# SBUF placement of the attention weight buffers for the second layer

A Trainium2 kernel in raw Bass, reviewed for correctness before it was run.

## The reference

~~~python
import math
import jax, jax.numpy as jnp
from jax import lax
import numpy as np
D_MODEL = 1024
BATCH = 1
SEQ = 256
DEPTH = 2
DEC_BATCH = 1
DEC_SEQ = 64
PAST_LEN = 128
CHUNK = 64
Q_BLOCK = 128
HEAD_DIM = 64
MIX_WIDTH = D_MODEL
H_MEM = 4
MEM_WIDTH = H_MEM * HEAD_DIM
SELF_WIDTH = MIX_WIDTH - MEM_WIDTH
H_A = SELF_WIDTH // (2 * HEAD_DIM)
H_B = SELF_WIDTH // HEAD_DIM
N_MEM = 256
N_BUCKETS = 32
REL_MAX_DIST = 128
D_FF = ((8 * D_MODEL // 3 + 127) // 128) * 128
N_A = DEPTH // 2
N_B = DEPTH - N_A
EPS = 1e-6
NEG_INF = -1e30
SCALE = HEAD_DIM ** -0.5
kernel_name = 'yoco_diff_fox_streaming_step'
def rms_norm(x, g):
    xf = x.astype(jnp.float32)
    y = xf * lax.rsqrt(jnp.mean(xf * xf, axis=-1, keepdims=True) + EPS)
    return (y * g.astype(jnp.float32)).astype(x.dtype)
def macaron_half(x, g, w_in, w_out):
    a, b = jnp.split(rms_norm(x, g) @ w_in, 2, axis=-1)
    return x + 0.5 * ((jax.nn.silu(a) * b) @ w_out)
def t5_bucket(rel):
    nb = N_BUCKETS // 2
    n = -rel
    ret = jnp.where(n < 0, nb, 0).astype(jnp.int32)
    n = jnp.abs(n)
    max_exact = nb // 2
    nf = jnp.maximum(n, 1).astype(jnp.float32)
    large = max_exact + (jnp.log(nf / max_exact) / math.log(REL_MAX_DIST / max_exact)
                         * (nb - max_exact)).astype(jnp.int32)
    large = jnp.minimum(large, nb - 1)
    return ret + jnp.where(n < max_exact, n, large)
def rel_bias(qpos, kpos, table):
    buckets = t5_bucket(kpos[None, :] - qpos[:, None])
    return jnp.transpose(table[buckets], (2, 0, 1)).astype(jnp.float32)
def block_sweep(core, qs):
    B, S = qs[0].shape[:2]
    nblk = S // Q_BLOCK
    blocks = tuple(jnp.moveaxis(a.reshape((B, nblk, Q_BLOCK) + a.shape[2:]), 1, 0) for a in qs)
    def body(args):
        qp = args[0] * Q_BLOCK + jnp.arange(Q_BLOCK, dtype=jnp.int32)
        return core(qp, *args[1:])
    out = lax.map(body, (jnp.arange(nblk, dtype=jnp.int32),) + blocks)
    return jnp.moveaxis(out, 0, 1).reshape((B, S) + out.shape[3:])
def run_attention(core, qs, is_prompt):
    if is_prompt:
        return block_sweep(core, qs)
    qpos = PAST_LEN + jnp.arange(qs[0].shape[1], dtype=jnp.int32)
    return core(qpos, *qs)
def memory_kv(mem, g_mem, w_mkv, g_km):
    B, M, _ = mem.shape
    km, vm = jnp.split(rms_norm(mem, g_mem) @ w_mkv, 2, axis=-1)
    km = rms_norm(km.reshape(B, M, H_MEM, HEAD_DIM), g_km)
    return km, vm.reshape(B, M, H_MEM, HEAD_DIM)
def memory_attn(qm, km, vm):
    s = jnp.einsum('bqhd,bmhd->bhqm', qm, km).astype(jnp.float32) * SCALE
    p = jax.nn.softmax(s, axis=-1)
    return jnp.einsum('bhqm,bmhd->bqhd', p.astype(vm.dtype), vm)
def shared_kv(x, g_kv, w_kv, b_f, g_kb):
    B, S, _ = x.shape
    kb, vb, fl = jnp.split(rms_norm(x, g_kv) @ w_kv, [SELF_WIDTH, 2 * SELF_WIDTH], axis=-1)
    kb = rms_norm(kb.reshape(B, S, H_B, HEAD_DIM), g_kb)
    vb = vb.reshape(B, S, H_B, HEAD_DIM)
    logf = jax.nn.log_sigmoid((fl + b_f).astype(jnp.float32))
    return kb, vb, logf
def diff_layer(x, k_past, v_past, km, vm, p, rel_table, lam_init, is_prompt):
    x = macaron_half(x, p['g_ffn1'], p['w_ffn1_in'], p['w_ffn1_out'])
    B, S, _ = x.shape
    hn = rms_norm(x, p['g_attn'])
    q, k, v, qm = jnp.split(hn @ p['w_in'], [SELF_WIDTH, 2 * SELF_WIDTH, 3 * SELF_WIDTH], axis=-1)
    q = rms_norm(q.reshape(B, S, H_A, 2, HEAD_DIM), p['g_q'])
    k = rms_norm(k.reshape(B, S, H_A, 2, HEAD_DIM), p['g_k'])
    v = v.reshape(B, S, H_A, 2 * HEAD_DIM)
    qm = rms_norm(qm.reshape(B, S, H_MEM, HEAD_DIM), p['g_qm'])
    if is_prompt:
        k_all, v_all = k, v
    else:
        k_all = jnp.concatenate([k_past.astype(k.dtype), k], axis=1)
        v_all = jnp.concatenate([v_past.astype(v.dtype), v], axis=1)
    kpos = jnp.arange(k_all.shape[1], dtype=jnp.int32)
    f32 = jnp.float32
    lam = (jnp.exp(jnp.sum(p['lam_q1'].astype(f32) * p['lam_k1'].astype(f32)))
           - jnp.exp(jnp.sum(p['lam_q2'].astype(f32) * p['lam_k2'].astype(f32))) + lam_init)
    def core(qp, qb):
        visible = (kpos[None, :] // CHUNK) <= (qp[:, None] // CHUNK)
        bias = jnp.where(visible[None], rel_bias(qp, kpos, rel_table), NEG_INF)
        s = jnp.einsum('bqhcd,bkhcd->bchqk', qb, k_all).astype(f32) * SCALE + bias
        pm = jax.nn.softmax(s, axis=-1)
        w = pm[:, 0] - lam * pm[:, 1]
        return jnp.einsum('bhqk,bkhe->bqhe', w.astype(v_all.dtype), v_all)
    o = run_attention(core, (q,), is_prompt)
    o = rms_norm(o, p['g_sub']) * (1.0 - lam_init)
    om = memory_attn(qm, km, vm)
    mix = jnp.concatenate([o.reshape(B, S, SELF_WIDTH), om.reshape(B, S, MEM_WIDTH)], axis=-1)
    x = x + mix @ p['w_out']
    x = macaron_half(x, p['g_ffn2'], p['w_ffn2_in'], p['w_ffn2_out'])
    return x, k, v
def fox_layer(x, kb, vb, cb, km, vm, p, is_prompt):
    x = macaron_half(x, p['g_ffn1'], p['w_ffn1_in'], p['w_ffn1_out'])
    B, S, _ = x.shape
    hn = rms_norm(x, p['g_attn'])
    qb, qm = jnp.split(hn @ p['w_in'], [SELF_WIDTH], axis=-1)
    qb = rms_norm(qb.reshape(B, S, H_B, HEAD_DIM), p['g_q'])
    qm = rms_norm(qm.reshape(B, S, H_MEM, HEAD_DIM), p['g_qm'])
    cq = cb[:, cb.shape[1] - S:]
    kpos = jnp.arange(kb.shape[1], dtype=jnp.int32)
    ck = jnp.moveaxis(cb, 2, 1)[..., None, :]
    def core(qp, qblk, cqblk):
        s = jnp.einsum('bqhd,bkhd->bhqk', qblk, kb).astype(jnp.float32) * SCALE
        decay = jnp.moveaxis(cqblk, 2, 1)[..., :, None] - ck
        visible = kpos[None, :] <= qp[:, None]
        pm = jax.nn.softmax(jnp.where(visible, s + decay, NEG_INF), axis=-1)
        return jnp.einsum('bhqk,bkhd->bqhd', pm.astype(vb.dtype), vb)
    o = run_attention(core, (qb, cq), is_prompt)
    om = memory_attn(qm, km, vm)
    mix = jnp.concatenate([o.reshape(B, S, SELF_WIDTH), om.reshape(B, S, MEM_WIDTH)], axis=-1)
    x = x + mix @ p['w_out']
    x = macaron_half(x, p['g_ffn2'], p['w_ffn2_in'], p['w_ffn2_out'])
    return x
def setup_inputs(seed: int = 0) -> dict:
    key = jax.random.key(seed)
    keys = jax.random.split(key, 48)
    cnt = [0]
    def nrm(shape, scale=1.0):
        k = keys[cnt[0]]
        cnt[0] += 1
        return scale * jax.random.normal(k, shape, jnp.float32)
    def gain(shape):
        return 1.0 + 0.01 * nrm(shape)
    d = D_MODEL
    return {
        'x_prompt': nrm((BATCH, SEQ, d)),
        'x_sample': nrm((DEC_BATCH, DEC_SEQ, d)),
        'mem_prompt': nrm((BATCH, N_MEM, d)),
        'cache_a_k': nrm((N_A, DEC_BATCH, PAST_LEN, H_A, 2, HEAD_DIM)),
        'cache_a_v': nrm((N_A, DEC_BATCH, PAST_LEN, H_A, 2 * HEAD_DIM)),
        'cache_b_k': nrm((DEC_BATCH, PAST_LEN, H_B, HEAD_DIM)),
        'cache_b_v': nrm((DEC_BATCH, PAST_LEN, H_B, HEAD_DIM)),
        'cache_b_logf': jax.nn.log_sigmoid(3.0 + nrm((DEC_BATCH, PAST_LEN, H_B))),
        'cache_mem_k': nrm((DEPTH, DEC_BATCH, N_MEM, H_MEM, HEAD_DIM)),
        'cache_mem_v': nrm((DEPTH, DEC_BATCH, N_MEM, H_MEM, HEAD_DIM)),
        'rel_table': nrm((N_BUCKETS, H_A), 0.5),
        'g_ffn1': gain((DEPTH, d)),
        'w_ffn1_in': nrm((DEPTH, d, 2 * D_FF), d ** -0.5),
        'w_ffn1_out': nrm((DEPTH, D_FF, d), D_FF ** -0.5),
        'g_attn': gain((DEPTH, d)),
        'g_ffn2': gain((DEPTH, d)),
        'w_ffn2_in': nrm((DEPTH, d, 2 * D_FF), d ** -0.5),
        'w_ffn2_out': nrm((DEPTH, D_FF, d), D_FF ** -0.5),
        'w_out': nrm((DEPTH, MIX_WIDTH, d), MIX_WIDTH ** -0.5),
        'g_mem': gain((DEPTH, d)),
        'w_mkv': nrm((DEPTH, d, 2 * MEM_WIDTH), d ** -0.5),
        'g_qm': gain((DEPTH, HEAD_DIM)),
        'g_km': gain((DEPTH, HEAD_DIM)),
        'w_in_a': nrm((N_A, d, 3 * SELF_WIDTH + MEM_WIDTH), d ** -0.5),
        'g_qa': gain((N_A, HEAD_DIM)),
        'g_ka': gain((N_A, HEAD_DIM)),
        'lam_q1': nrm((N_A, HEAD_DIM), 0.1),
        'lam_k1': nrm((N_A, HEAD_DIM), 0.1),
        'lam_q2': nrm((N_A, HEAD_DIM), 0.1),
        'lam_k2': nrm((N_A, HEAD_DIM), 0.1),
        'g_sub': gain((N_A, 2 * HEAD_DIM)),
        'w_in_b': nrm((N_B, d, SELF_WIDTH + MEM_WIDTH), d ** -0.5),
        'g_qb': gain((N_B, HEAD_DIM)),
        'g_kv': gain((d,)),
        'w_kv': nrm((d, 2 * SELF_WIDTH + H_B), d ** -0.5),
        'b_f': 3.0 + 0.5 * nrm((H_B,)),
        'g_kb': gain((HEAD_DIM,)),
    }
def reference(x_prompt, x_sample, mem_prompt, cache_a_k, cache_a_v, cache_b_k, cache_b_v,
              cache_b_logf, cache_mem_k, cache_mem_v, rel_table, g_ffn1, w_ffn1_in, w_ffn1_out,
              g_attn, g_ffn2, w_ffn2_in, w_ffn2_out, w_out, g_mem, w_mkv, g_qm, g_km,
              w_in_a, g_qa, g_ka, lam_q1, lam_k1, lam_q2, lam_k2, g_sub, w_in_b, g_qb,
              g_kv, w_kv, b_f, g_kb):
    y_p, y_s = x_prompt, x_sample
    ak_p, av_p, ak_s, av_s, mk_p, mv_p = [], [], [], [], [], []
    for l in range(DEPTH):
        common = {'g_ffn1': g_ffn1[l], 'w_ffn1_in': w_ffn1_in[l], 'w_ffn1_out': w_ffn1_out[l],
                  'g_attn': g_attn[l], 'g_ffn2': g_ffn2[l], 'w_ffn2_in': w_ffn2_in[l],
                  'w_ffn2_out': w_ffn2_out[l], 'w_out': w_out[l], 'g_qm': g_qm[l]}
        km_p, vm_p = memory_kv(mem_prompt, g_mem[l], w_mkv[l], g_km[l])
        mk_p.append(km_p)
        mv_p.append(vm_p)
        km_s, vm_s = cache_mem_k[l], cache_mem_v[l]
        if l < N_A:
            p = dict(common, w_in=w_in_a[l], g_q=g_qa[l], g_k=g_ka[l], lam_q1=lam_q1[l],
                     lam_k1=lam_k1[l], lam_q2=lam_q2[l], lam_k2=lam_k2[l], g_sub=g_sub[l])
            lam_init = 0.8 - 0.6 * math.exp(-0.3 * l)
            y_p, k_new, v_new = diff_layer(y_p, None, None, km_p, vm_p, p, rel_table, lam_init, True)
            ak_p.append(k_new)
            av_p.append(v_new)
            y_s, k_new, v_new = diff_layer(y_s, cache_a_k[l], cache_a_v[l], km_s, vm_s, p,
                                           rel_table, lam_init, False)
            ak_s.append(k_new)
            av_s.append(v_new)
            if l == N_A - 1:
                kb_p, vb_p, lf_p = shared_kv(y_p, g_kv, w_kv, b_f, g_kb)
                kb_s, vb_s, lf_s = shared_kv(y_s, g_kv, w_kv, b_f, g_kb)
                cb_p = jnp.cumsum(lf_p, axis=1)
                kb_all_s = jnp.concatenate([cache_b_k.astype(kb_s.dtype), kb_s], axis=1)
                vb_all_s = jnp.concatenate([cache_b_v.astype(vb_s.dtype), vb_s], axis=1)
                cb_s = jnp.cumsum(jnp.concatenate([cache_b_logf.astype(jnp.float32), lf_s], axis=1), axis=1)
        else:
            b = l - N_A
            p = dict(common, w_in=w_in_b[b], g_q=g_qb[b])
            y_p = fox_layer(y_p, kb_p, vb_p, cb_p, km_p, vm_p, p, True)
            y_s = fox_layer(y_s, kb_all_s, vb_all_s, cb_s, km_s, vm_s, p, False)
    return (y_p, y_s, jnp.stack(ak_p), jnp.stack(av_p), kb_p, vb_p, lf_p, jnp.stack(mk_p), jnp.stack(mv_p),
            jnp.stack(ak_s), jnp.stack(av_s), kb_s, vb_s, lf_s)
_drawn_inputs = setup_inputs
def setup_inputs(seed=0):
    import zlib
    import numpy as np
    out = dict(_drawn_inputs(seed))
    spreads = {}
    factors = {'cache_b_logf': 200.0,
     'g_ffn1': 8.0,
     'g_attn': 5.048,
     'g_ffn2': 22.618,
     'g_mem': 16.114,
     'g_qm': 8.0,
     'g_km': 21.119,
     'g_qa': 8.0,
     'g_ka': 5.738,
     'g_sub': 64.0,
     'g_qb': 64.0,
     'g_kv': 77.867,
     'g_kb': 30.518,
     'cache_b_k': 36.323,
     'cache_b_v': 49.075,
     'lam_q2': 3.848,
     'b_f': 5.47}
    for name, (base, spread) in spreads.items():
        noise = np.random.default_rng([zlib.crc32(name.encode()), seed]).standard_normal(out[name].shape)
        drawn = base * np.exp(spread * noise) if base else spread * noise
        out[name] = __import__('jax').numpy.asarray(drawn.astype(out[name].dtype))
    for name, factor in factors.items():
        out[name] = (out[name] * factor).astype(out[name].dtype)
    return out
~~~

## The kernel before

This version passed the check below.

Parts that the change does not touch are left out, as marked.

~~~python
import math
from contextlib import ExitStack
import concourse.bass as bass
import numpy as np
from concourse import mybir
F32 = mybir.dt.float32
F32R = mybir.dt.float32r
ALU = mybir.AluOpType
ACT = mybir.ActivationFunctionType
AX = mybir.AxisListType
P = 128
D = 1024
KD = D // P
D_FF = 2816
KF = D_FF // P
ROWS_P, ROWS_S, PAST, N_MEM = 256, 64, 128, 256
R = ROWS_P + ROWS_S
HD = 64
H_A, H_B, H_MEM = 6, 12, 4
N_BUCKETS = 32
EPS = 1e-6
SCALE = HD ** -0.5
NEG = -1e30
LAM_INIT = 0.8 - 0.6 * math.exp(-0.3 * 0)
BLK = KD * 256
BLK_OUT = (KF // 2) * P
NREL = ROWS_P + P - 1
GAIN = {n: KD * i for i, n in enumerate(
    ["mem0", "mem1", "ffn1_0", "attn_0", "ffn2_0", "kv", "ffn1_1", "attn_1", "ffn2_1"])}
HGAIN = {n: 9 * KD + i for i, n in enumerate(
    ["qa", "ka", "qm0", "qm1", "km0", "km1", "qb", "kb", "sub"])}
NGAIN = 9 * KD + 9
STAGES = [("in0", 11, 44, KD), ("mkv0", 1, 4, KD), ("mkv1", 1, 4, KD), ("out0", 8, 8, 0), ("pa", 5, 20, KD), ("wo0", 2, 8, 0),
          ("in1", 11, 44, KD), ("out1", 8, 8, 0), ("kv", 3, 12, KD),
          ("in2", 11, 44, KD), ("out2", 8, 8, 0), ("pb", 2, 8, KD), ("wo1", 2, 8, 0),
          ("in3", 11, 44, KD), ("out3", 8, 8, 0)]
PAIR0, TILE0, XN0 = {}, {}, {}
_n = _t = _x = 0
for _name, _pairs, _tiles, _xs in STAGES:
    PAIR0[_name], TILE0[_name], XN0[_name] = _n, _t, _x
    _n, _t, _x = _n + _pairs, _t + _tiles, _x + _xs
NEXT = {a[0]: b[0] for a, b in zip(STAGES, STAGES[1:])}
KIND = {"mkv": BLK, "in": BLK, "out": BLK_OUT, "pa": BLK, "pb": BLK, "wo": BLK, "kv": BLK}
def block_size(stage):
    return KIND[stage.rstrip("0123456789")]
NORM = {"in0": 0, "mkv0": 1, "pa": 2, "in1": 3, "kv": 4, "pb": 5, "in3": 6}
HNORM = {"mkv0": (0, 2, 0), "mkv1": (1, 2, 2), "pa_k": (2, 6, 4), "pa_q": (3, 6, 10), "pa_m": (4, 2, 16),
         "sub": (5, 6, 18), "kv": (6, 6, 24), "pb_m": (7, 2, 30), "pb_q": (8, 6, 32)}
IN_MS = ("pa_q", "pb_m")
HEAD_FREE = {"mkv0": 0, "mkv1": 1, "pa_k": 2, "pa_q": 2, "pa_m": 3, "sub": 5, "kv": 6, "pb_m": 7, "pb_q": 7}
AUX0 = {"mkv0": 0}
AUX0["mkv1"] = AUX0["mkv0"] + 2
AUX0["pa_q"] = AUX0["mkv1"] + 2
AUX0["pa_v"] = AUX0["pa_q"] + 4
AUX0["pa_q4"] = AUX0["pa_v"] + 5
AUX0["pa_m"] = AUX0["pa_q4"] + 2
AUX0["kv"] = AUX0["pa_m"] + 2
AUX0["dec"] = AUX0["kv"] + 1 + 6 + 1
ROWS = {"mkv0": (0, 2, N_MEM), "mkv1": (1, 2, N_MEM), "pa_k": (2, 6, R), "kv": (3, 6, R)}
SCALED = {"mkv0": 0, "mkv1": 2, "pa_k": 4, "kv": 10}
AUX0["pb_m"] = AUX0["dec"] + 2
WF = KD * HD + HD
def offsets(sizes):
    at, table = 0, {}
    for name, n in sizes:
        table[name] = (at, n)
        at += n
    return table, at
EARLY_AT, EARLY = offsets([("gain", NGAIN), ("ones_d", 1), ("eps", 1), ("ident", P)])
SELECT_AT, SELECT = offsets([("selq", 14 + P), ("selo", 15 + P), ("spread", 8 * P)])
LATE_AT, LATE = offsets([("causal", 256), ("zero", 1), ("bf", H_B), ("clf", H_B)])
CHUNKED = [(0, 0, 0, 0, 64), (1, 0, 64, 128, 128), (2, 0, 192, 256, 192), (3, 1, 0, 512, 256), (4, 1, 256, 768, 192)]
def attention_units(layer):
    heads, memory = [], []
    for t in range(6):
        if layer == 0:
            heads.append(dict(kind="diff", tile=t, q=[t] * 5, segs=CHUNKED,
                              turn=[(0, 0, 0), (128, 1, 64), (256, 2, 128), (384, 2, 256),
                                    (512, 3, 192), (640, 3, 320), (768, 4, 384), (896, 4, 448)]))
            continue
        heads.append(dict(kind="fox", tile=t, q=[t] * 5, segs=CHUNKED,
                          turn=[(0, 0, 0), (128, 0, 128), (256, 0, 256), (384, 1, 0),
                                (512, 0, 384), (640, 1, 128), (768, 1, 256), (896, 1, 384)],
                          turned=(512, 512)))
    memory.append(dict(kind="mem_s", tile=6, q=[6, 7], segs=[(4, 0, 0, 0, 256), (4, 1, 0, 512, 256)],
                       turn=[(0, 0, 0), (128, 1, 0), (512, 0, 128), (640, 1, 128)], turned=(256, 256)))
    for t in (6, 7):
        memory.append(dict(kind="mem", tile=t, q=[t] * 4,
                           segs=[(c, c // 2, 256 * (c % 2), 256 * c, 256) for c in range(4)],
                           turn=[(0, 0, 0), (128, 1, 0), (256, 0, 128), (384, 1, 128),
                                 (512, 0, 256), (640, 1, 256), (768, 0, 384), (896, 1, 384)],
                           turned=(512, 512)))
    return memory + heads if layer else heads + memory
START = [(0, 1), (1, 2), (2, 4), (4, 6), (6, 8)]
LAST = len(START) - 1
HALF_AT = {3: 0, 4: 1}
ROW_BANK = [4, 5, 2, 3, 4, 5]
STORED = {"in1": 16 * 6, "in2": 16 * 7}
UNITS = [attention_units(0), attention_units(1)]
NU = len(UNITS[0])
EW = 1024
DEC = 832
DEC_HI = 640
def encoder_kernel(nc, a):
    ctx = ExitStack()
    with ctx:
        def sb(name, shape, dt=F32, where=ctx):
            return where.enter_context(nc.sbuf_tensor(name, shape, dt))
        def sem(name):
            return ctx.enter_context(nc.semaphore(name))
        raw = [sb(f"raw{s}", [P, BLK]) for s in range(2)]
        whi = [sb(f"whi{s}", [P, BLK], F32R) for s in range(2)]
        wlo = [sb(f"wlo{s}", [P, BLK], F32R) for s in range(2)]
        x = sb("x", [P, KD, R])
        with ExitStack() as region:
            ew12 = sb("ew12", [P, 2, EW], F32, region)
            sb("between", [P, EW], F32, region)
        xhi = sb("xhi", [P, KD, R], F32R)
        xlo = sb("xlo", [P, KD, R], F32R)
        with ExitStack() as region:
            hhi = sb("hhi", [P, KF, R], F32R, region)
            hlo = sb("hlo", [P, KF, R], F32R, region)
        with ExitStack() as region:
            wfs = sb("wfs", [P, WF], F32R, region)
        with ExitStack() as region:
            sb("below", [P, 14 * R], F32, region)
            dec = sb("dec", [P, DEC], F32R, region)
        qk = sb("qk", [P, 14, R])
        vT = sb("vT", [P, 6, R])
        mixhi = sb("mixhi", [P, KD, R], F32R)
        mixlo = sb("mixlo", [P, KD, R], F32R)
        with ExitStack() as region:
            sb("beneath", [P, 8 * R], F32, region)
            memt = sb("memt", [P, KD, N_MEM], F32, region)
        with ExitStack() as region:
            sb("lower", [P, 8 * R], F32, region)
            late_rows = sb("late_rows", [P, 6 * R], F32, region)
        with ExitStack() as region:
            sb("under", [P, 4 * 640], F32, region)
        with ExitStack() as region:
            ew_late = sb("ew_late", [P, 3, EW], F32, region)
        qz = sb("qz", [P, 8, 5, P])
        rt0, rt1, rt2 = sb("rt0", [P, R]), sb("rt1", [P, R]), sb("rt2", [P, R])
        with ExitStack() as region:
            turns = sb("turns", [P, DEC + DEC_HI], F32R, region)
        with ExitStack() as region:
            gate = sb("gate", [P, 2, R], F32, region)
            silu = sb("silu", [P, 2, R], F32, region)
            up = sb("up", [P, 2, R], F32, region)
            hid = sb("hid", [P, 2, R], F32, region)
            lz = sb("lz", [P, 3, H_B], F32, region)
            lt = sb("lt", [P, 6, 3, H_B], F32, region)
            sq = sb("sq", [P, 2, R], F32, region)
            wf = sb("wf", [P, WF], F32, region)
        pt = sb("pt", [P, 2, EW])
        ew0 = sb("ew0", [P, EW])
        dg = sb("dg", [P, 2, 5, HD])
        idd = sb("idd", [P, HD])
        early_rows = pt[:].rearrange("p a b -> p (a b)")
        hsq = sb("hsq", [P, R])
        ew = [ew0[:], ew12[:, 0], ew12[:, 1]]
        def weights_at(u):
            return ew[u % 3] if u < NU else ew_late[:, u % 3]
        hsq_hi = sb("hsq_hi", [P, 2, R], F32R)
        hsq_lo = sb("hsq_lo", [P, 2, R], F32R)
        with ExitStack() as region:
            memhi = sb("memhi", [P, KD, N_MEM], F32R, region)
            memlo = sb("memlo", [P, KD, N_MEM], F32R, region)
        with ExitStack() as region:
            bias8 = sb("bias8", [P, H_A, 256], F32, region)
        kbT = sb("kbT", [P, 6, R])
        vrow = sb("vrow", [P, 3, 768])
        with ExitStack() as region:
            sq8 = sb("sq8", [P, KD, R], F32, region)
        with ExitStack() as region:
            vmT = sb("vmT", [P, 4, N_MEM], F32, region)
        ckT = sb("ckT", [P, 6, PAST])
        cv = sb("cv", [P, 768])
        kmT = sb("kmT", [P, 2, 2, N_MEM])
        with ExitStack() as region:
            hot = sb("hot", [N_BUCKETS, NREL + 1], F32, region)
            table = sb("table", [N_BUCKETS, H_A], F32, region)
            trel = sb("trel", [H_A, NREL + 1], F32, region)
            lamv = sb("lamv", [P, 4, HD], F32, region)
            lamt = sb("lamt", [P, 2, HD], F32, region)
        vm = sb("vm", [P, 2, 2, N_MEM])
        cmk = sb("cmk", [P, 2, N_MEM])
        cmv = sb("cmv", [P, 2, N_MEM])
        ssum = sb("ssum", [P, R])
        r = sb("r", [P, R])
        rs = sb("rs", [P, R], F32R)
        early = sb("early", [P, EARLY])
        select = sb("select", [P, SELECT], F32R)
        late = sb("late", [P, LATE])
        gsub = sb("gsub", [P, 1])
        lam = sb("lam", [P, 4])
        nb = sb("nb", [P, 2, 5])
        sm = sb("sm", [P, 2, 5])
        rc = sb("rc", [P, 2, 5])
        lf = sb("lf", [P, 3, H_B])
        lf8 = sb("lf8", [P, 4, H_B])
        lf8_hi = sb("lf8_hi", [P, 3 * H_B + P], F32R)
        lf8_lo = sb("lf8_lo", [P, 3 * H_B + P], F32R)
        zT = qk[0:H_B, 13, :]
        rows_out = nc.dram_tensor("rows_out", [4, 12, R], F32, kind="Internal").ap()
        scratch = nc.dram_tensor("bias_scratch", [64, H_A, NREL + 1], F32, kind="Internal").ap()
        banks = [ctx.enter_context(nc.psum_tensor(f"bank{i}", [P, 512], F32)) for i in range(6)]
        aux = [banks[4], banks[5]]
        OB = ctx.enter_context(nc.psum_tensor("outs", [P, 1024], F32))
        MS, HS = OB[:, 0:512], OB[:, 512:1024]
        def part(array, offsets, name):
            o, n = offsets[name]
            return array[:, o:o + n]
        ident, gain, ones_d, epsc = (part(early, EARLY_AT, n) for n in ("ident", "gain", "ones_d", "eps"))
        selq, selo, spread = (part(select, SELECT_AT, n) for n in ("selq", "selo", "spread"))
        causal, zero, bfb, clf = (part(late, LATE_AT, n) for n in ("causal", "zero", "bf", "clf"))
        def out_tile_of(t):
            return qk[:, t if t < 6 else t + 6, :]
        def tile_a(j):
            return qk[:, 6 + j, :] if j < 6 else qk[:, j - 6, :] if j < 12 else vT[:, j - 12, :] if j < 18 else qk[:, j - 6, :]
        def tile_b(j):
            return qk[:, 6 + j, :] if j < 2 else qk[:, j - 2, :]
        def row_tile(hn, j):
            n, tiles, w = ROWS[hn]
            return rows_of(hn)[:, j * w:(j + 1) * w]
        def rows_of(hn):
            n, tiles, w = ROWS[hn]
            if hn == "kv":
                return late_rows[:]
            return early_rows[:, 512 * n:512 * n + tiles * w] if n < 2 else early_rows[:, 0:tiles * w]
        def acc_bank(stage, j):
            if stage == "pb" and j >= 6:
                return MS if j == 6 else banks[5]
            return banks[(TILE0[stage] + j) % 4]
        def pair_of(column):
            return spread[:, column * P:(column + 1) * P]
        landed = [sem(f"landed{s}") for s in range(2)]
        hi_ready = [sem(f"hi_ready{s}") for s in range(2)]
        lo_ready = [sem(f"lo_ready{s}") for s in range(2)]
        half_used = sem("half_used")
        acc_ready = sem("acc_ready")
        acc_free = sem("acc_free")
        xn_hi = sem("xn_hi")
        xn_lo = sem("xn_lo")
        sq_ready = sem("sq_ready")
        ssum_step = sem("ssum_step")
        ms_ready = sem("ms_ready")
        root = sem("root")
        r_ready = sem("r_ready")
        hsq_ready = sem("hsq_ready")
        hsq_raw = sem("hsq_raw")
        hlo_ready = sem("hlo_ready")
        hstat = sem("hstat")
        hr_ready = sem("hr_ready")
        aux_ready = sem("aux_ready")
        aux_free = sem("aux_free")
        silu_out = sem("silu_out")
        hid_ready = sem("hid_ready")
        hh_ready = sem("hh_ready")
        hl_ready = sem("hl_ready")
        s_ready = sem("s_ready")
        s_taken = sem("s_taken")
        exp_done = sem("exp_done")
        rc_ready = sem("rc_ready")
        w_ready = sem("w_ready")
        w_first = sem("w_first")
        pads_clear = sem("pads_clear")
        w_second = sem("w_second")
        pt_ready = sem("pt_ready")
        pt_first = sem("pt_first")
        pt_second = sem("pt_second")
        av_done = sem("av_done")
        o_taken = sem("o_taken")
        mix_hi = sem("mix_hi")
        mix_lo = sem("mix_lo")
        sub_row = sem("sub_row")
        sub_scaled = sem("sub_scaled")
        sub_hi = sem("sub_hi")
        sub_lo = sem("sub_lo")
        sub_rest = sem("sub_rest")
        zeroed = sem("zeroed")
        d_turns = sem("d_turns")
        dec_hi = sem("dec_hi")
        lf_step = sem("lf_step")
        lf_act = sem("lf_act")
        lf_ready = sem("lf_ready")
        wf_hi_ready = sem("wf_hi_ready")
        wf_lo_ready = sem("wf_lo_ready")
        lam_sum = sem("lam_sum")
        lam_exp = sem("lam_exp")
        trel_ready = sem("trel_ready")
        bias_in = sem("bias_in")
        dve_chain = sem("dve_chain")
        d_mem = sem("d_mem")
        d_piece = [sem(f"d_piece{q}") for q in range(LAST)]
        d_piece1 = [sem(f"d_piece1{q}") for q in range(LAST)]
        piece1_hi = sem("piece1_hi")
        ones_there = sem("ones_there")
        d_third = sem("d_third")
        first_half = sem("first_half")
        third_hi = sem("third_hi")
        third_lo = sem("third_lo")
        piece1_lo = sem("piece1_lo")
        piece_hi = sem("piece_hi")
        wo_half = sem("wo_half")
        kv_half = sem("kv_half")
        mkv_half = sem("mkv_half")
        hs_ready = sem("hs_ready")
        hs_free = sem("hs_free")
        wo_half_lo = sem("wo_half_lo")
        piece_lo = sem("piece_lo")
        d_early = sem("d_early")
        d_x = [sem(f"d_x{q}") for q in range(LAST + 1)]
        d_const = sem("d_const")
        d_cache_a = sem("d_cache_a")
        d_cache_b = sem("d_cache_b")
        d_scratch = sem("d_scratch")
        d_bias = sem("d_bias")
        d_out = sem("d_out")
        d_rows_out = sem("d_rows_out")
        d_rows = sem("d_rows")
        k_scaled = sem("k_scaled")
        const_loads = [(select, a["select"]), (late, a["late"]), (hot, a["hot"]), (table, a["table"]),
                       (lamv, a["lamv"])]
        CONST = 16 * len(const_loads)
        weights = {"mkv0": a["w_mkv"][0:2], "mkv1": a["w_mkv"][2:4], "pa": a["w_in_a"], "pb": a["w_in_b"],
                   "kv": a["w_kv"], "wo0": a["w_out"][0:4], "wo1": a["w_out"][4:8],
                   "in0": a["w_ffn1_in"][0:22], "in1": a["w_ffn2_in"][0:22],
                   "in2": a["w_ffn1_in"][22:44], "in3": a["w_ffn2_in"][22:44],
                   "out0": a["w_ffn1_out"][0:16], "out1": a["w_ffn2_out"][0:16],
                   "out2": a["w_ffn1_out"][16:32], "out3": a["w_ffn2_out"][16:32]}
        block = ctx.enter_context(nc.Block())
        @block.sync
        def _(sp):
            def load_pair(stage, i, n):
                size = block_size(stage)
                for s in range(2):
                    if not isinstance(n, int) or n >= 1:
                        sp.wait_ge(lo_ready[s], n)
                    sp.dma_start(raw[s][:, 0:size].unsqueeze(1),
                                 weights[stage][bass.ds(2 * i + s, 1)].rearrange("o p m -> p o m")
                                 ).then_inc(landed[s], 16)
            def load_stage(stage, first=0, end=None):
                end = end or dict((q[0], q[1]) for q in STAGES)[stage]
                if end - first > 1:
                    with sp.Fori(first, end) as i:
                        load_pair(stage, i, PAIR0[stage] + i)
                else:
                    load_pair(stage, first, PAIR0[stage] + first)
            stores = [0]
            def store(dst, src):
                sp.dma_start(dst, src).then_inc(d_out, 16)
                stores[0] += 1
            x_v = a["xT"]
            for q, (k0, k1) in enumerate(START):
                own = slice(256 * k0, 256 * k1)
                sp.dma_start(x[:, k0:k1], x_v[:, k0:k1]).then_inc(d_x[q], 16)
                sp.dma_start(raw[0][:, own], weights["in0"][0][:, own]
                             ).then_inc(d_piece[q] if q < LAST else landed[0], 16)
                if q:
                    sp.dma_start(raw[1][:, own], weights["in0"][1][:, own]
                                 ).then_inc(d_piece1[q] if q < LAST else landed[1], 16)
            sp.wait_ge(piece_lo, 3)
            sp.dma_start(raw[0][:, 0:BLK // 2], weights["in0"][2][:, 0:BLK // 2]).then_inc(d_third, 16)
            sp.wait_ge(lo_ready[0], 1)
            sp.dma_start(raw[0][:, BLK // 2:BLK], weights["in0"][2][:, BLK // 2:BLK]).then_inc(landed[0], 16)
            sp.wait_ge(lo_ready[1], 1)
            sp.dma_start(raw[1][:], weights["in0"][3]).then_inc(landed[1], 16)
            sp.dma_start(memt[:], a["memT"]).then_inc(d_mem, 16)
            load_stage("in0", 2)
            load_stage("mkv0")
# ... lines 372 to 390 left out
            load_stage("in1")
            sp.wait_ge(av_done, NU)
            sp.dma_start(ckT[:], a["cbkT"].rearrange("(k p) r -> p k r", p=P)).then_inc(d_cache_b, 16)
            sp.dma_start(cv[:], a["cbv"]).then_inc(d_cache_b, 16)
# ... lines 395 to 420 left out
        def _(pe):
# ... lines 422 to 513 left out
            def ffn_in(stage, tail=None, stats=None):
# ... lines 515 to 558 left out
                if stage == "in0":
                    first_pieces()
                    body(1, False, lambda j: stats() if j == 3 else None, halves=True)
                    with pe.Fori(1, 5) as i:
                        body(2 * i, False)
                        body(2 * i + 1, False)
# ... lines 565 to 567 left out
                if tail:
                    body(1, False, lambda j: tail(1, j))
                    body(2, False, lambda j: tail(2, j))
                    with pe.Fori(0, 4) as i:
                        body(2 * i + 3, False)
                        body(2 * i + 4, False)
                else:
                    with pe.Fori(0, 5) as i:
                        body(2 * i + 1, False)
                        body(2 * i + 2, False)
            def ffn_out(stage, after=None):
# ... lines 579 to 601 left out
                else:
                    with pe.Fori(1, 4) as i:
                        body(i, False)
            def attention(layer):
                units, u0 = UNITS[layer], NU * layer
                def scores(i):
                    if i >= len(units):
# ... lines 609 to 759 left out
                def run_memory_first():
# ... lines 761 to 775 left out
                    for i in range(2, len(units)):
# ... lines 777 to 781 left out
                        if i == 6:
                            pe.wait_ge(s_taken, 2 * (u0 + NU))
                            pe.wait_ge(hi_ready[0], PAIR0["wo1"] + 1)
                            mix_inputs(1, (6, 7))
# ... lines 786 to 856 left out
            V_CHUNKS = [(0, P), (P, P), (256, 64)]
# ... lines 858 to 979 left out
        def _(act):
# ... lines 981 to 1066 left out
            def ffn_in(stage, after=None):
# ... lines 1068 to 1085 left out
                if after:
                    for i in range(4):
                        body(i, None)
                        after(i)
                with act.Fori(4 if after else 0, 10) as i:
                    body(i, None)
                body(10, block_size(NEXT[stage]))
            def ffn_out(stage, gname, xn, after=None):
# ... lines 1094 to 1118 left out
                else:
                    with act.Fori(0, 3) as i:
                        body(i, None)
                body(3, block_size(NEXT[stage]) if stage in NEXT else 0)
# ... lines 1123 to 1133 left out
            def attention(layer):
                units, u0 = UNITS[layer], NU * layer
                def exps(i, bank):
                    if i >= len(units):
# ... lines 1138 to 1361 left out
        def _(dve):
# ... lines 1363 to 1468 left out
            def ffn_in(stage, after=None, within=None):
# ... lines 1470 to 1498 left out
                if within:
                    for i in range(3):
                        body(i, BLK, lambda j, i=i: within(i, j))
                with dve.Fori(4 if after else 3 if within else 0, 10) as i:
                    body(i, BLK)
                body(10, block_size(NEXT[stage]))
            def ffn_out(stage, gname, xn, after=None):
# ... lines 1506 to 1531 left out
                else:
                    with dve.Fori(0, 3) as i:
                        body(i, None)
                body(3, block_size(NEXT[stage]) if stage in NEXT else 0)
# ... lines 1536 to 1548 left out
            def attention(layer):
                units, u0 = UNITS[layer], NU * layer
                def maxima(i, bank):
                    if i >= len(units):
# ... lines 1553 to 1557 left out
                    for n, (c, b, at, to, keys) in enumerate(unit["segs"]):
# ... lines 1559 to 1561 left out
                        if unit["kind"] == "diff":
                            add = bias8[:, unit["tile"], low:low + keys]
                        elif unit["kind"] == "fox":
                            add = causal[:, low:low + keys]
# ... lines 1566 to 1902 left out
        def _(pool):
# ... lines 1904 to 1933 left out
            def attention(layer):
                units, u0 = UNITS[layer], NU * layer
                def normalise(i):
                    if i >= len(units):
# ... lines 1938 to 2017 left out
            for half in range(2):
                pool.dma_start(bias8[64 * half:64 * half + 64], shifted).then_inc(d_bias, 16)
            add_squares(2, R)
            pool.wait_ge(acc_ready, TILE0["pa"])
# ... lines 2022 to 2038 left out
OUTPUTS = {"o_yT": (D, R), "o_akT": (768, R), "o_avT": (768, R), "o_bkT": (768, R), "o_bvT": (768, R),
           "o_lf": (R, H_B), "o_mkT": (2, 256, N_MEM), "o_mv": (2, N_MEM, 256)}
OUT_NAMES = list(OUTPUTS)
# ... lines 2042 to 2078 left out
def _layout(i):
# ... lines 2080 to 2105 left out
    o["gain"] = np.concatenate([c.reshape(KD, P).T for c in cols] + [np.tile(h, 2)[:, None] for h in heads]
# ... lines 2107 to 2121 left out
def kernel(**inputs):
    import concourse.bacc as bacc
    from concourse.bass_utils import run_bass_kernel_spmd
    nc = bacc.Bacc("TRN2", target_bir_lowering=False, num_devices=1, dynamic_dma_scratch_size=2048)
    arrays = {f"in_{k}": v for k, v in _layout(inputs).items()}
    aps = {k[3:]: nc.dram_tensor(k, v.shape, F32, kind="ExternalInput").ap() for k, v in arrays.items()}
    aps.update({k: nc.dram_tensor(k, s, F32, kind="ExternalOutput").ap() for k, s in OUTPUTS.items()})
# ... lines 2129 to 2145 left out
~~~

## The change

The change removes the dedicated three-buffer `ew_late` array that held the second layer's softmax weights on top of the `qz` storage. The second layer instead reuses the first layer's rotation of `ew0` and `ew12`. The middle slot is redirected to a flat 1024-word view of `bias8`, the relative-position bias that only the first layer's differential heads add. This frees the `qz` area of late weights and keeps the three-deep rotation without new SBUF.

~~~diff
--- before.py
+++ after.py
@@ -136,10 +136,8 @@
             sb("lower", [P, 8 * R], F32, region)
             late_rows = sb("late_rows", [P, 6 * R], F32, region)
         with ExitStack() as region:
             sb("under", [P, 4 * 640], F32, region)
-        with ExitStack() as region:
-            ew_late = sb("ew_late", [P, 3, EW], F32, region)
         qz = sb("qz", [P, 8, 5, P])
         rt0, rt1, rt2 = sb("rt0", [P, R]), sb("rt1", [P, R]), sb("rt2", [P, R])
         with ExitStack() as region:
             turns = sb("turns", [P, DEC + DEC_HI], F32R, region)
@@ -159,16 +157,17 @@
         early_rows = pt[:].rearrange("p a b -> p (a b)")
         hsq = sb("hsq", [P, R])
         ew = [ew0[:], ew12[:, 0], ew12[:, 1]]
         def weights_at(u):
-            return ew[u % 3] if u < NU else ew_late[:, u % 3]
+            return second if u >= NU and u % 3 == 1 else ew[u % 3]
         hsq_hi = sb("hsq_hi", [P, 2, R], F32R)
         hsq_lo = sb("hsq_lo", [P, 2, R], F32R)
         with ExitStack() as region:
             memhi = sb("memhi", [P, KD, N_MEM], F32R, region)
             memlo = sb("memlo", [P, KD, N_MEM], F32R, region)
         with ExitStack() as region:
             bias8 = sb("bias8", [P, H_A, 256], F32, region)
+        second = bias8[:].rearrange("p h c -> p (h c)")[:, 0:EW]
         kbT = sb("kbT", [P, 6, R])
         vrow = sb("vrow", [P, 3, 768])
         with ExitStack() as region:
             sq8 = sb("sq8", [P, KD, R], F32, region)
~~~

## The check

The check is the build for the chip, then a run in the instruction-level simulator with its race detector on. The run must end, and the outputs must be finite and agree with the reference within bounds. The ways it can end:

A. it passes
B. a data race: two accesses to the same memory (SBUF, PSUM or DRAM) that nothing orders, a PSUM bank conflict among them
C. a semaphore race: a wait that different increments can meet, or an increment or clear that is not ordered with a wait and can change what the wait sees
D. deadlock or hang: instructions wait on each other for ever, whether the build finds the cycle, the simulator stops, or the run times out
E. NaN or inf turns up in an output or on the way
F. wrong values: finite, but they differ from the reference by more than the check allows
G. a read of memory that was never written or still holds another tile's data, or an access out of bounds
H. the build refuses the kernel: no space, an operand or instruction that the hardware rules do not allow, or a check of the builder such as low-precision accumulation
I. the chip stops the program with an error

## The review, before the run

**How the buffers alias.** Tensors opened under `region` are released at the end of their `with`, and the next allocation takes the same bytes. `memhi`/`memlo`, `bias8` and then `kbT` therefore start at one address. `bias8` is 6 x 256 = 1536 words per partition, and `kbT = sb("kbT", [P, 6, R])` is 6 x 320 = 1920 words. The new `second` is the first `EW` = 1024 words of `bias8`, hence words 0..1023 of `kbT`: tiles 0, 1 and 2 whole, and the first 64 words of tile 3.

**Lifetime of `kbT`.** It is not scoped to a region. By its name and shape it holds the shared keys that the `kv` stage produces after layer 0 and that layer 1's fox units must read. `bias8` is dead in layer 1, because only `unit["kind"] == "diff"` adds it. The bytes are not dead.

**Trip by trip.** `NU` = 9, so layer 1 has u = 9..17, and `u % 3 == 1` picks u = 10, 13, 16, which are units 1, 4 and 7. Layer 1 runs memory units first, so unit 1 is a `mem` unit whose four segments write `to` = 0, 256, 512, 768 with 256 keys each. That covers all 1024 words.
- Those writes land on key tiles 0..2 and part of 3 before fox units 3..6 have finished with them.
- Unit 4 (fox, tile 1) writes columns 0..63, 128..447 and 512..959, again inside key tiles 0..2.

**What orders the two.** The scores for a unit read `kbT` on PE, while the exponentials write `weights_at(u)` on ACT. The score banks and `s_taken` form a pipeline that runs ahead. The visible `if i == 6: pe.wait_ge(s_taken, 2 * (u0 + NU))` needs all nine units' scores issued by the time unit 6 is handled, so scores lead by at least two units.
- Scores of unit 5 read key tile 2, words 640..959. They need the older banks to be released.
- The exponential of unit 4 needs unit 4's scores, and it writes words 640..959.
- The existing semaphores protect score banks and weight slots. Nothing in the change adds a wait between a `kbT` read and a write to `second`, so these accesses can be unordered.
- If a Pool `normalise` rescales the same slot in place, it adds another writer to these bytes.

Where the order happens to hold, the keys are already overwritten with softmax weights and the fox outputs are wrong. The race detector should speak first. An output store still reading `kbT` would be a further conflicting access; its wait is not visible.

**The other two slots.**
- `ew0` shares bytes with `hid`, `lz`, `lt` and `sq`, which belong to the feed-forward and gate work before attention. Layer 0 already reuses it after an FFN, so this looks safe.
- `ew12[:, 1]` is words 1024..2047 of `xhi`. Unit 2's exponential follows unit 2's scores on PE, so it is safe if those come after the last `pb` matmul. That order is in omitted code.
- `xhi` is next written for `in3`, after `wo1` has consumed every mix tile, so that end is ordered.

**Zero pads.** Fox weights need columns 64..127, 448..511 and 960..1023 to be zero, and the memory units dirty some of them. The clearing must follow `weights_at`; the diff suggests it does, since no other use of `ew_late` had to change.

**Build.** `second` is bound before any engine body calls `weights_at`. The rearrange is contiguous, the slice 0:1024 fits in 1536, and the dtype is still F32. Removing a region does not move `qz`, so no new space is needed.

**Counts.** No semaphore increment or wait changes, so a deadlock or semaphore race is unlikely. Overwritten keys are finite softmax weights, so NaN is unlikely.

**Least trusted place:** `second = bias8[:]...[:, 0:EW]`, directly above `kbT = sb("kbT", [P, 6, R])`.

Chances: A 9%, B 66%, C 1%, D 1%, E 2%, F 18%, G 1%, H 1%, I 1%.

Forecast: B

## The result

The version read memory that it had not written, or went out of bounds.

~~~text
RuntimeError: Attempt to read data for sbuf tensor kbT (id: 54) accessed memory that's potentially conflicting with
  - bias8 (line 108, 
~~~

## The repair

A later version passed the same check. Against the failing version:

~~~diff
--- before.py
+++ after.py
@@ -119,18 +119,19 @@
         xlo = sb("xlo", [P, KD, R], F32R)
         with ExitStack() as region:
             hhi = sb("hhi", [P, KF, R], F32R, region)
             hlo = sb("hlo", [P, KF, R], F32R, region)
         with ExitStack() as region:
             wfs = sb("wfs", [P, WF], F32R, region)
         with ExitStack() as region:
             sb("below", [P, 14 * R], F32, region)
             dec = sb("dec", [P, DEC], F32R, region)
+            second = sb("second", [P, EW], F32, region)
         qk = sb("qk", [P, 14, R])
         vT = sb("vT", [P, 6, R])
         mixhi = sb("mixhi", [P, KD, R], F32R)
         mixlo = sb("mixlo", [P, KD, R], F32R)
         with ExitStack() as region:
             sb("beneath", [P, 8 * R], F32, region)
             memt = sb("memt", [P, KD, N_MEM], F32, region)
         with ExitStack() as region:
             sb("lower", [P, 8 * R], F32, region)
@@ -152,27 +153,26 @@
             wf = sb("wf", [P, WF], F32, region)
         pt = sb("pt", [P, 2, EW])
         ew0 = sb("ew0", [P, EW])
         dg = sb("dg", [P, 2, 5, HD])
         idd = sb("idd", [P, HD])
         early_rows = pt[:].rearrange("p a b -> p (a b)")
         hsq = sb("hsq", [P, R])
         ew = [ew0[:], ew12[:, 0], ew12[:, 1]]
         def weights_at(u):
-            return second if u >= NU and u % 3 == 1 else ew[u % 3]
+            return second[:] if u >= NU and u % 3 == 1 else ew[u % 3]
         hsq_hi = sb("hsq_hi", [P, 2, R], F32R)
         hsq_lo = sb("hsq_lo", [P, 2, R], F32R)
         with ExitStack() as region:
             memhi = sb("memhi", [P, KD, N_MEM], F32R, region)
             memlo = sb("memlo", [P, KD, N_MEM], F32R, region)
         with ExitStack() as region:
             bias8 = sb("bias8", [P, H_A, 256], F32, region)
-        second = bias8[:].rearrange("p h c -> p (h c)")[:, 0:EW]
         kbT = sb("kbT", [P, 6, R])
         vrow = sb("vrow", [P, 3, 768])
         with ExitStack() as region:
             sq8 = sb("sq8", [P, KD, R], F32, region)
         with ExitStack() as region:
             vmT = sb("vmT", [P, 4, N_MEM], F32, region)
         ckT = sb("ckT", [P, 6, PAST])
         cv = sb("cv", [P, 768])
         kmT = sb("kmT", [P, 2, 2, N_MEM])
~~~

## Which parts matter

Each of these was run through the same check:

- only the part of the repair at lines 128 to 128 (from `qk = sb("qk", [P, 14, R])`) of the failing version: read memory that it had not written, or went out of bounds, as before
- only the part of the repair at lines 161 to 161 (from `return second if u >= NU and u % 3 == 1 else ew[u % 3]`) of the failing version: read memory that it had not written, or went out of bounds, as before
- the repair without its part at lines 161 to 161 (from `return second if u >= NU and u % 3 == 1 else ew[u % 3]`) of the failing version: passed the check
- the repair without its part at lines 169 to 169 (from `second = bias8[:].rearrange("p h c -> p (h c)")[:, 0:EW]`) of the failing version: read memory that it had not written, or went out of bounds, as before

## Why

**The fault.** Two lines cause it:
- `second = bias8[:].rearrange("p h c -> p (h c)")[:, 0:EW]`
- `return second if u >= NU and u % 3 == 1 else ew[u % 3]`

`bias8` is allocated inside a `with ExitStack() as region:` block that closes at once. The next tensor, `kbT = sb("kbT", [P, 6, R])`, therefore starts at the same address. `bias8` has 6 x 256 = 1536 words per partition and `kbT` has 6 x 320 = 1920. `second` is words 0..1023, which are key tiles 0, 1 and 2 (words 0..959) and the first 64 words of tile 3.

**Order of events.** `NU` is 9, so the second layer runs u = 9..17 and its slots with `u % 3 == 1` are u = 10, 13 and 16. Those are units 1, 4 and 7.

`return memory + heads if layer else heads + memory` puts the memory units first, so unit 1 is a `mem` unit. Its four segments of 256 keys write all 1024 words. By then `kbT` holds the shared keys, which the fox units still need. The bytes thus pass from `bias8` (layer 0) to `kbT` (the `kv` stage) and back to `bias8` (layer 1 weights through `second`).

Here the simulator refused a read through one tensor of bytes that another tensor had since taken. Hence the message: a read of `kbT` met memory conflicting with `bias8`. Layer 0's own writes to `bias8` cannot be the cause alone, because the version before had the same overlay and passed.

The `line 108` in the message is the `return where.enter_context(nc.sbuf_tensor(name, shape, dt))` of the helper `sb`. It is the line at which every such tensor is made, and it does not name the conflicting write.

**The repair.** It allocates `second = sb("second", [P, EW], F32, region)` after `dec` and deletes the `bias8` view. In that region `below` takes 14 x 320 = 4480 words, exactly the size of `qk`. `dec` takes the next 832, and `second` the 1024 after those. `second` therefore lies on words 832..1855 of the 1920-word `vT`, beside `dec` and clear of `kbT`. In the visible code `tile_b` places layer 1's projections in `qk` only, and nothing visible uses `vT` in layer 1's attention; the omitted code cannot be checked, but the repaired version passed. This is a cure: the weights no longer overwrite the keys.

**Which parts matter.**
- The allocation alone fails as before. The later assignment to `second` still rebinds the name before `weights_at` is called, so the view of `bias8` is what gets used.
- The repair without the deletion fails for the same reason.
- The change to `second[:]` alone fails, and the repair without it passes. It has nothing to do with the fault.
- The deletion alone is not run. It would leave `second` without a value, so the allocation and the deletion are needed together.

**Not settled.** The message is cut off, and much of the attention code and the output stores is left out. Which instruction read `kbT` is not shown: it could be a fox unit's score matmul or another reader, such as a store. The run stopped at that read, so whether the same overlap would also be reported as a data race is unknown.

## On a chip

Yes, by the code: the softmax weights and the keys share physical words, so a key read after such a write would use softmax weights and the second layer's fox outputs would be finite but wrong. The simulator's refusal by tensor is not a chip behaviour that anything shown supports, so the damage would be silent; no chip run is shown.

## The review in hindsight

The review found the cause. It placed `second` on words 0..1023 of `kbT`, said "The bytes are not dead", counted units 1, 4 and 7, and named the right line as least trusted. It then chose letter B and left G at 1%.

The step that went wrong is "Where the order happens to hold, the keys are already overwritten with softmax weights and the fox outputs are wrong. The race detector should speak first." This assumed that an ordered overlap could only end in wrong values, so that the race detector was the sole early check. A read through `kbT` of bytes last written through `bias8` is a read of another tile's data, and the simulator refuses it even when semaphores order the two.

The review's own facts were enough. Unit 1 covers the whole of `second`, while fox units 3 to 6 read tiles 0 to 3 after it in the unit order. A stale read was therefore close to certain, while a race depended on waits in omitted code.

## What to carry to other kernels

When a buffer is moved onto a tensor that looks finished, list every other tensor allocated over the same bytes and ask whether any of them is live; here `bias8` was finished but `kbT` was not. Count the overlap in words, and follow the bytes from owner to owner up to the last reader. If the old owner is written again while the newer one still has readers, expect the simulator to stop at the read as another tile's data, even when the accesses are ordered. When a repair rebinds a name, remove the old binding too, because the later assignment wins.
